# A change to a kernel

A Trainium2 kernel in raw Bass. Each change is traced through the code before it is run; then its result is given, and at the end why.

## The inputs

From the reference program:

~~~python
D_MODEL = 1024
BATCH = 1
SEQ = 256
DEPTH = 2
HEAD_DIM = 64
ROPE_THETA = 10000.0
NORM_EPS = 1e-6
Q_BLOCK = 128
NEG_INF = -1e30
NSA_Q_HEADS = 8
NSA_KV_HEADS = 2
NSA_GROUP = NSA_Q_HEADS // NSA_KV_HEADS
N_BRANCH = 3
CMP_LEN = 32
CMP_STRIDE = 16
CMP_HIDDEN = 256
SLC_LEN = 64
SLC_TOPN = 16
WIN_LEN = 512
FORCE_BONUS = 1e4
DIL_PAIRS = ((128, 1), (512, 4), (2048, 16))
DIL_N_GROUPS = len(DIL_PAIRS)
DIL_HEADS_PER_GROUP = 4
DIL_SLOT_HEADS = DIL_N_GROUPS * DIL_HEADS_PER_GROUP
DIL_MAX_WINDOW = max(w for w, _ in DIL_PAIRS)
SB_HEADS = D_MODEL // HEAD_DIM
D_FF = 2816
CONV_WIDTH = 3
NSA_Q_COLS = NSA_Q_HEADS * HEAD_DIM
NSA_KV_COLS = 2 * N_BRANCH * NSA_KV_HEADS * HEAD_DIM
NSA_GATE_COLS = NSA_Q_HEADS * N_BRANCH
DIL_COLS = 3 * DIL_SLOT_HEADS * HEAD_DIM
EVEN_IN = NSA_Q_COLS + NSA_KV_COLS + NSA_GATE_COLS + DIL_COLS
EVEN_OUT = NSA_Q_HEADS * HEAD_DIM + DIL_HEADS_PER_GROUP * HEAD_DIM
ODD_IN = 3 * SB_HEADS * HEAD_DIM
ODD_OUT = SB_HEADS * HEAD_DIM
def setup_inputs(seed: int = 0) -> dict:
    key = jax.random.key(seed)
    ks = jax.random.split(key, 13)
    n_even = (DEPTH + 1) // 2
    n_odd = DEPTH // 2
    f32 = jnp.float32
    def w(k, shape, fan_in):
        return jax.random.normal(k, shape, f32) * fan_in ** -0.5
    return {
        'x': jax.random.normal(ks[0], (BATCH, SEQ, D_MODEL), f32),
        'norm_g': 1.0 + 0.05 * jax.random.normal(ks[1], (DEPTH, 4, D_MODEL), f32),
        'even_w_in': w(ks[2], (n_even, D_MODEL, EVEN_IN), D_MODEL),
        'even_w_out': w(ks[3], (n_even, EVEN_OUT, D_MODEL), EVEN_OUT),
        'cmp_pe': 0.02 * jax.random.normal(ks[4], (n_even, 2, CMP_LEN, HEAD_DIM), f32),
        'cmp_w1': w(ks[5], (n_even, 2, CMP_LEN * HEAD_DIM, CMP_HIDDEN), CMP_LEN * HEAD_DIM),
        'cmp_w2': w(ks[6], (n_even, 2, CMP_HIDDEN, HEAD_DIM), CMP_HIDDEN),
        'odd_w_in': w(ks[7], (n_odd, D_MODEL, ODD_IN), D_MODEL),
        'odd_w_out': w(ks[8], (n_odd, ODD_OUT, D_MODEL), ODD_OUT),
        'ffn_w_up': w(ks[9], (DEPTH, D_MODEL, 2 * D_FF), D_MODEL),
        'ffn_conv_w': w(ks[10], (DEPTH, CONV_WIDTH, 2 * D_FF), CONV_WIDTH),
        'ffn_conv_b': 0.02 * jax.random.normal(ks[11], (DEPTH, 2 * D_FF), f32),
        'ffn_w_down': w(ks[12], (DEPTH, D_FF, D_MODEL), D_FF),
    }
def setup_inputs(seed=0):
    import zlib
    import numpy as np
    out = dict(_drawn_inputs(seed))
    spreads = {}
    factors = {}
    for name, (base, spread) in spreads.items():
        noise = np.random.default_rng([zlib.crc32(name.encode()), seed]).standard_normal(out[name].shape)
        drawn = base * np.exp(spread * noise) if base else spread * noise
        out[name] = jnp.asarray(drawn.astype(out[name].dtype))
    for name, factor in factors.items():
        out[name] = (out[name] * factor).astype(out[name].dtype)
    return out
~~~

## The kernel

This version passes the check below. Parts that the changes do not touch are left out, as marked.

~~~python
from contextlib import ExitStack
import numpy as np
import concourse.bass as bass
from concourse import mybir
F32 = mybir.dt.float32
F32R = mybir.dt.float32r
BF16 = mybir.dt.bfloat16
U32 = mybir.dt.uint32
ALU = mybir.AluOpType
ACT = mybir.ActivationFunctionType
AX = mybir.AxisListType
P = 128
SEQ = 256
TT = SEQ // P
D = 1024
KT = D // P
HD = 64
EPS = 1e-6
NEG = -1e30
NSA_HEADS = 8
NSA_G = 2
NSA_PER = NSA_HEADS // NSA_G
BRANCH = 3
CMP_LEN = 32
CMP_STRIDE = 16
NC = (SEQ - CMP_LEN) // CMP_STRIDE + 1
CPAD = 32
NCP = 16
CM = P // NCP
CMP_H = 256
CKT = CMP_LEN * HD // P
DIL = (1, 4, 16)
DIL_WINDOW = (128, 512, 2048)
NG = len(DIL)
SLOTS = 4
D_FF = 2816
FT = D_FF // P
TAPS = 3
SB_HEADS = 16
SCALE = HD ** -0.5
BLK = 512
UNIT = 4 * BLK
RING = 4
LOOK = 2
UP_CHUNKS = 2 * FT * P // BLK
EVEN_KT = (NSA_HEADS + SLOTS) * HD // P
STAGES = [("in0", 7 * 2 + 4), ("out0", 2 * EVEN_KT // 4), ("up0", UP_CHUNKS * 2), ("down0", 2 * FT // 4),
          ("in1", 6 * 2), ("out1", 2 * KT // 4), ("up1", UP_CHUNKS * 2), ("down1", 2 * FT // 4)]
FIRST_UNIT = {}
NUNITS = 0
for _name, _n in STAGES:
    FIRST_UNIT[_name] = NUNITS
    NUNITS += _n
TQ, TDQ, TDK, TSLC, TWIN = 0, 4, 10, 16, 17
V_KC, V_VC, V_SLC, V_WIN, V_DIL = 0, 128, 256, 384, 512
TABLES, LATE = 3, 6
def build(nc, x, weights, wgate, cmpw2, pe2, gpre, gpost, convw, rope, ropec, cmask, rows, masks, identf, tri,
          out):
    ctx = ExitStack()
    with ctx:
        def sem(name):
            return ctx.enter_context(nc.semaphore(name))
        def sb(name, shape, dt=F32, c=ctx):
            return c.enter_context(nc.sbuf_tensor(name, shape, dt))
        h = sb("h", [P, TT, D])
        xn = sb("xn", [P, TT, D])
        xhi = sb("xhi", [P, KT, SEQ], F32R)
        xlo = sb("xlo", [P, KT, SEQ], F32R)
        raw = sb("raw", [P, RING, UNIT])
        whi = sb("whi", [P, RING, UNIT], F32R)
        wlo = sb("wlo", [P, RING, UNIT], F32R)
        c_gpre = sb("c_gpre", [P, D])
        c_gpost = sb("c_gpost", [P, D])
# ... lines 74 to 103 left out
        b = a.enter_context(ExitStack())
        t12 = sb("t12", [P, 2, TT, BLK], F32, b)
        mask_f = t12[:, 0, :, :].rearrange("p t (m c) -> p (t m) c", c=SEQ)
        c_wg = sb("c_wg", [P, KT, NSA_HEADS * BRANCH], F32, b)
        x2 = sb("x2", [P, 4, P], F32, b)
        gatesT = x2[0:2 * CPAD, 0:2, :].rearrange("p k c -> p (k c)")
# ... lines 110 to 131 left out
        ps = ctx.enter_context(nc.psum_tensor("ps", [P, 8, BLK], F32))
# ... lines 133 to 137 left out
        out_done = sem("out_done")
        raw_in = [sem(f"raw_in{s}") for s in range(RING)]
        first_in = [sem(f"first_in{i}") for i in range(4)]
        first_hi, first_lo = sem("first_hi"), sem("first_lo")
        hi_done, lo_done, unit_used = sem("hi_done"), sem("lo_done"), sem("unit_used")
        half_set, mask_cast = sem("half_set"), sem("mask_cast")
        pre_sq, pre_ms, pre_rstd, pre_xn, pre_tr, pre_hi, pre_lo = (
            sem("pre_" + s) for s in ("sq", "ms", "rstd", "xn", "tr", "hi", "lo"))
        y_done = [sem(f"y_done{t}") for t in range(TT)]
        post_sq, post_ms, post_rstd, post_yg, post_h = (
# ... lines 148 to 165 left out
        sb_z, sb_absd, sb_exp1, sb_ln, sb_spd, sb_sph, sb_spl, sb_cum, sb_prob, sb_pv, sb_ohi, sb_olo = (
            sem("sb_" + s) for s in ("z", "absd", "exp1", "ln", "spd", "sph", "spl", "cum", "prob", "pv", "ohi", "olo"))
        up_tok, up_staged, up_turned, up_ident, up_tap1, up_free, up_gelu, up_hf, up_hi, up_lo = (
            sem("up_" + s) for s in ("tok", "staged", "turned", "ident", "tap1", "free", "gelu", "hf", "hi", "lo"))
        EVEN_STEPS = [("unit", 0, 0), ("unit", 0, 1), ("gate",), ("unit", 1, 0), ("gateT",), ("x2T",), ("unit", 1, 1),
# ... lines 171 to 175 left out
        ODD_STEPS = [("unit", c, half) for c in range(6) for half in range(2)]
        ODD_TILE = {1: 0, 2: SB_HEADS // 2, 3: 4, 4: SB_HEADS // 2 + 4}
        EVEN_ACT = 3
        EVEN_ROT = 5
        ITEMS = [("dil", j, t) for j in range(SLOTS) for t in range(TT)] + \
                [("nsa", i, t) for i in range(NSA_PER) for t in range(TT)]
        NI = len(ITEMS)
        TURNS = [n for n, (kind, j, t) in enumerate(ITEMS) if t == TT - 1 and (kind == "nsa" or j % 2)]
        PC_TURN, PC_VALUES = 2, (4, 6)
        SPLIT_AT = (14, 15, 16, 17)
        NP = SB_HEADS // 2
        def sb_bank(n):
            return 2 * ((n + 2) % 3)
        def s_half(n):
            return 4 * (n % 2)
        NSA0 = SLOTS // 2
        TILE_OF = [j // 2 if kind == "dil" else NSA0 + j for kind, j, _ in ITEMS]
        def turns_before(n):
            return sum(1 for m in TURNS if m < n)
        def wide_before(n):
            return sum(1 for m in range(n) if ITEMS[m][2])
        def ends(steps, first):
            u, found = first, {}
            for step in steps:
                if step[0] in ("unit", "cmp1"):
                    u += 1
                    if step[2] == 1:
                        found[step[:2]] = u
            return found
        EVEN_END, ODD_END = ends(EVEN_STEPS, FIRST_UNIT["in0"]), ends(ODD_STEPS, FIRST_UNIT["in1"])
        TILE_MAJOR = [(c, t) for t in range(TT) for c in range(2)]
        HALF_MAJOR = [(c, t) for c in range(2) for t in range(TT)]
        Y_ORDER = [TILE_MAJOR, HALF_MAJOR, HALF_MAJOR, HALF_MAJOR]
        Y_BANK = (0, 4, 2, 4)
        T_BANK = (4, 4, 0, 0)
        UP_BANK = (4, 6)
        HALVED = 2
        def uhalf(i):
            return slice(i * UNIT // 2, (i + 1) * UNIT // 2)
        def colhalf(c):
            return slice(c * BLK, (c + 1) * BLK)
        def maps_of(n):
            return NG if ITEMS[n][0] == "dil" else 4
        block = ctx.enter_context(nc.Block())
        @block.sync
        def _(sp):
            sp.dma_start(h[:, 0, :], x[0:P, :]).then_inc(x_in[0], 16)
            for u in range(HALVED):
                for i in range(2):
                    sp.dma_start(raw[:, u, uhalf(i)], weights[u, :, uhalf(i)]).then_inc(first_in[2 * u + i], 16)
            sp.dma_start(h[:, 1, :], x[P:2 * P, :]).then_inc(x_in[1], 16)
            for u in range(HALVED, RING):
                sp.dma_start(raw[:, u, :], weights[u]).then_inc(raw_in[u], 16)
            for signal, dst, src in ((wg_in, c_wg[:], wgate), (tables_in, mask_f, masks), (tables_in, c_rope[:], rope),
                                     (tables_in, c_pe2[:], pe2), (late_in, c_w2[:], cmpw2),
                                     (late_in, c_ropec[:], ropec), (late_in, c_cmask[:], cmask),
                                     (late_in, c_rows[:], rows), (late_in, c_tri[:], tri), (late_in, c_conv[:], convw)):
                sp.dma_start(dst, src).then_inc(signal, 16)
            rounds = (NUNITS - RING) // RING
            with sp.Fori(0, rounds) as i:
                for s in range(RING):
                    sp.wait_ge(lo_done, RING * i + (s + 1))
                    sp.dma_start(raw[:, s, :], weights[bass.ds(RING * i + (RING + s), 1)]
                                 .rearrange("u p n -> (u p) n")).then_inc(raw_in[s], 16)
            for u in range(RING + rounds * RING, NUNITS):
                sp.wait_ge(lo_done, u - RING + 1)
                sp.dma_start(raw[:, u % RING, :], weights[u]).then_inc(raw_in[u % RING], 16)
            for t in range(TT):
                for c in range(2):
                    sp.wait_ge(post_h, 2 * (3 * TT + t) + c + 1)
                    sp.dma_start(out[t * P:(t + 1) * P, colhalf(c)], h[:, t, colhalf(c)]).then_inc(out_done, 16)
            sp.wait_ge(out_done, 16 * 2 * TT)
        @block.scalar
        def _(act):
            def load_gain(dst, src, p, signal):
                act.dma_start(dst[:], src[p:p + 1, :].partition_broadcast(P)
                              .rearrange("p a n -> p (a n)")).then_inc(signal, 16)
# ... lines 253 to 255 left out
            def split(slot, at, wait_used):
                act.wait_ge(raw_in[slot], 16 * (at[1] - (1 if slot < HALVED else 0)))
                if wait_used:
                    act.wait_ge(unit_used, at[0] - (RING - 1))
                act.copy(whi[:, slot, :], raw[:, slot, :]).then_inc(hi_done, 1)
            def split_half(u, i):
                slot = u % RING
                if u < HALVED:
                    act.wait_ge(first_in[2 * u + i], 16)
                elif i == 0:
                    act.wait_ge(raw_in[slot], 16 * (u // RING + 1 - (1 if slot < HALVED else 0)))
                    act.wait_ge(unit_used, u - (RING - 1))
                act.copy(whi[:, slot, uhalf(i)], raw[:, slot, uhalf(i)]).then_inc(hi_done if i else first_hi, 1)
            def split_ahead(u):
                v = u + LOOK
                if v < NUNITS:
                    split(v % RING, (v, v // RING + 1), v >= RING)
            def squares(p, t):
                for c in range(2):
                    if p == 0:
                        act.wait_ge(x_in[t], 16)
                    else:
                        act.wait_ge(post_h, 2 * ((p - 1) * TT + t) + c + 1)
                    act.activation(xn[:, t, colhalf(c)], h[:, t, colhalf(c)], ACT.Square, scale=D ** -0.5,
                                   accum_out=meanh[:, 0, t, c:c + 1]).then_inc(pre_sq, 1)
            def pre(p):
                squares(p, 0)
                post_squares(p - 1, 1)
                pre_his(p, 0)
                squares(p, 1)
                pre_his(p, 1)
                if p < 3:
                    next_gpre(p)
                load_gain(c_gpost, gpost, p, gpost_in)
            def next_gpre(p):
                act.wait_ge(pre_xn, 2 * TT * (p + 1))
                load_gain(c_gpre, gpre, p + 1, gpre_in)
            def pre_his(p, t):
                for c in range(2):
                    act.wait_ge(pre_tr, 2 * (p * TT + t) + c + 1)
                    act.copy(xhi[:, 4 * c:4 * c + 4, t * P:(t + 1) * P],
                             ps[:, T_BANK[p] + 2 * t + c, :].rearrange("p (k c) -> p k c", c=P)).then_inc(pre_hi, 1)
            def post_squares(p, part):
                order = Y_ORDER[p]
                cut = 2 if p == 0 else 3
                for c, t in order[:cut] if part == 0 else order[cut:]:
                    act.wait_ge(y_done[t], 2 * p + c + 1)
                    act.activation(xn[:, t, colhalf(c)], ps[:, Y_BANK[p] + 2 * t + c, :], ACT.Square,
                                   scale=D ** -0.5, accum_out=meanh[:, 1, t, c:c + 1]).then_inc(post_sq, 1)
            def plain_stage(name, ahead=0):
                for u in range(FIRST_UNIT[name] + ahead, FIRST_UNIT[name] + dict(STAGES)[name]):
                    split_ahead(u)
            squares(0, 0)
            split_half(0, 0)
            pre_his(0, 0)
            split_half(0, 1)
            split_half(1, 0)
            split_half(1, 1)
            squares(0, 1)
            pre_his(0, 1)
            next_gpre(0)
            load_gain(c_gpost, gpost, 0, gpost_in)
            def it_probs(n):
                kind, _, t = ITEMS[n]
                s, w, o, v = n % 2, P * (t + 1), s_half(n), n % 4
                act.wait_ge(it_max, n + 1)
                if n >= 2:
                    act.wait_ge(it_turned, n - 1)
                if kind == "dil":
                    act.activation(probs[:, s, 0:NG * w].rearrange("p (m c) -> p m c", c=w),
                                   psh[:, o:o + NG, 0:w], ACT.Exp, bias=stat[:, v, 0:1],
                                   accum_out=stat[:, v, 4:5]).then_inc(it_exp, 1)
                else:
                    for m in range(4):
                        act.activation(probs[:, s, m * w:(m + 1) * w], psh[:, o + m, 0:w], ACT.Exp,
                                       bias=stat[:, v, m:m + 1], accum_out=stat[:, v, 4 + m:5 + m]).then_inc(it_exp, 1)
            def it_turned_out(n):
                k = min(BLK, maps_of(n) * (ITEMS[n][2] + 1) * P)
                act.wait_ge(it_turned, n + 1)
                if n >= 2:
                    act.wait_ge(it_pv, n - 1)
                act.copy(probsT[:, n % 2, 0:k], ps[:, 4, 0:k]).then_inc(it_pT0, 1)
            def it_hi(n):
                act.wait_ge(ot_turned, turns_before(n) + 1)
                act.copy(xhi[:, TILE_OF[n], :], ps[:, 6 + n % 2, SEQ:2 * SEQ]).then_inc(ot_hi, 1)
            u = FIRST_UNIT["in0"]
            for step in EVEN_STEPS:
                if step[0] in ("unit", "cmp1"):
# ... lines 344 to 349 left out
                elif step == ("unit", 0, 1):
                    act.wait_ge(unit_used, EVEN_END["unit", 0])
                    for t in range(TT):
                        src = ps[:, t, 0:4 * HD].rearrange("p (k d) -> p k d", d=HD).unsqueeze(2)
                        act.copy(xn[:, 0, t * BLK:(t + 1) * BLK].rearrange("p (k e d) -> p k e d", e=2, d=HD),
                                 src.to_broadcast([P, 4, 2, HD]))
                    act.copy(vbuf[:, :, V_SLC:BLK], ps[:, 0:2, V_SLC:BLK]).then_inc(in_free_act, 1)
                elif step == ("gate",):
                    act.wait_ge(gate_ready, 1)
# ... lines 359 to 371 left out
                elif step[0] == "turn":
                    c = step[1]
                    n = 2 if c == 5 else 4
                    act.wait_ge(turned, c)
                    act.copy(qkT[:, 4 * (c - 1):4 * (c - 1) + n, :], psh[:, 8:8 + n, :]).then_inc(turned_out, 1)
# ... lines 377 to 392 left out
            for n in range(NI + 2):
# ... lines 394 to 402 left out
                if n in SPLIT_AT:
                    k = SPLIT_AT.index(n)
                    split_half(FIRST_UNIT["out0"] + LOOK + k // 2, k % 2)
            plain_stage("out0", 2)
            post_squares(0, 0)
            def ffn(layer):
                pre(2 * layer + 1)
                act.wait_ge(late_in, 16 * LATE)
                act.preload_act_table_set("gelu_apprx_tanh_and_others")
                u0, k0 = FIRST_UNIT[f"up{layer}"], layer * UP_CHUNKS
                def identities(par, at, cofs):
                    act.wait_ge(unit_used, u0 + 2 + 2 * at)
                    for bank in range(2):
                        for m in (2 * bank, 2 * bank + 1):
                            act.activation(conv[:, par, m, :], psh[:, 4 * par + m, :], ACT.Identity,
                                           scale=c_conv[:, bass.ds(cofs + (4 * m + 2), 1)],
                                           bias=c_conv[:, bass.ds(cofs + (4 * m + 3), 1)]).then_inc(up_ident, 1)
                def gelu(par, at):
                    act.wait_ge(up_free, 1 + k0 + 1 + at)
                    act.activation(act_g[:, par], conv[:, par, 0:2, :], ACT.Gelu_apprx_tanh).then_inc(up_gelu, 1)
                def hidden_hi(par, at, tile):
                    act.wait_ge(up_hf, 1 + k0 + 1 + at)
                    act.copy(hid_hi[:, tile, :], hidf[:, par]).then_inc(up_hi, 1)
                split_ahead(u0)
                act.wait_ge(up_tok, layer + 1)
                act.copy(xn[:, 0, 0:BLK], ps[:, UP_BANK[layer], :]).then_inc(up_staged, 1)
                split_ahead(u0 + 1)
                act.wait_ge(unit_used, u0 + 2)
                act.copy(xn[:, 1, 0:BLK], ps[:, UP_BANK[layer] + 1, :]).then_inc(up_staged, 1)
                act.wait_ge(up_turned, layer + 1)
                identities(0, 0, layer * UP_CHUNKS * 16)
                with act.Fori(0, (UP_CHUNKS - 1) // 2) as i:
                    for j in range(2):
                        par = (1 + j) % 2
                        for half in range(2):
                            v = u0 + 2 + 2 * j + half + LOOK
                            split(v % RING, (4 * i + v, i + (v // RING + 1)), True)
                        gelu(1 - par, 2 * i + j)
                        if j == 0:
                            act.wait_ge(up_hf, 1 + k0 + 2 * i)
                        else:
                            act.wait_ge(up_hf, 1 + k0 + 2 * i + 1)
                        identities(par, 2 * i + (1 + j), (2 * i + (1 + j)) * 16 + layer * UP_CHUNKS * 16)
                        hidden_hi(1 - par, 2 * i + j, bass.ds(4 * i + 2 * j, 2))
                last = UP_CHUNKS - 1
                split_ahead(FIRST_UNIT[f"down{layer}"])
                gelu(last % 2, last)
                hidden_hi(last % 2, last, slice(2 * last, 2 * last + 2))
# ... lines 451 to 453 left out
            def sb_soft(n):
                s = n % 3
                act.wait_ge(sb_absd, n + 1)
                act.activation(sb_sp[:, s], sb_sp[:, s], ACT.Exp).then_inc(sb_exp1, 1)
                act.wait_ge(sb_exp1, n + 1)
                act.activation(sb_sp[:, s], sb_sp[:, s], ACT.Ln, bias=1.0).then_inc(sb_ln, 1)
            def sb_soft_hi(n):
                act.wait_ge(sb_spd, n + 1)
                if n >= 2:
                    act.wait_ge(sb_cum, 2 * (n - 1))
                act.copy(sb_sphi[:, n % 2], sb_sp[:, n % 3]).then_inc(sb_sph, 1)
            def sb_weights(n):
                if n >= 2:
                    act.wait_ge(sb_pv, n - 1)
                for hd in range(2):
                    act.wait_ge(sb_cum, 2 * n + hd + 1)
                    act.activation(sb_a[:, n % 2, hd], ps[:, sb_bank(n) + hd, 0:384], ACT.Exp).then_inc(sb_prob, 1)
            def sb_hi(n):
                act.wait_ge(sb_pv, n + 1)
                act.copy(xhi[:, n, :], ps[:, 6 + n % 2, 0:SEQ]).then_inc(sb_ohi, 1)
            pre(2)
            u = FIRST_UNIT["in1"]
            for step in ODD_STEPS:
                if step[0] == "unit":
# ... lines 478 to 482 left out
                    if step[2] == 1:
# ... lines 484 to 487 left out
                        if c in (0, 5):
                            act.wait_ge(unit_used, ODD_END["unit", c])
                            act.copy(vbuf[:, :, (c // 5) * BLK:(c // 5 + 1) * BLK],
                                     ps[:, 2 * (c % 2):2 * (c % 2) + 2, :]).then_inc(in_free_act, 1)
            for n in range(NP + 1):
# ... lines 493 to 505 left out
        def _(dve):
            def split(slot, at):
                dve.wait_ge(hi_done, at + 1)
                dve.tensor_tensor(wlo[:, slot, :], raw[:, slot, :], whi[:, slot, :].bitcast(F32),
                                  ALU.subtract).then_inc(lo_done, 1)
            def split_half(u, i):
                slot = u % RING
                before = u if u < HALVED else HALVED + u - (FIRST_UNIT["out0"] + LOOK)
                if i == 0:
                    dve.wait_ge(first_hi, before + 1)
                else:
                    dve.wait_ge(hi_done, u + 1)
                    dve.wait_ge(first_lo, before + 1)
                dve.tensor_tensor(wlo[:, slot, uhalf(i)], raw[:, slot, uhalf(i)], whi[:, slot, uhalf(i)].bitcast(F32),
                                  ALU.subtract).then_inc(lo_done if i else first_lo, 1)
            def split_ahead(u):
                v = u + LOOK
                if v < NUNITS:
                    split(v % RING, v)
            def pre_ms_of(p, t):
                dve.wait_ge(pre_sq, 2 * (p * TT + t + 1))
                dve.tensor_scalar(ms[:, 0, t:t + 1], meanh[:, 0, t, 0:1], meanh[:, 0, t, 1:2], EPS, ALU.add,
                                  ALU.add).then_inc(pre_ms, 1)
            def pre_normed(p, t):
                dve.wait_ge(gpre_in, 16 * (p + 1))
                dve.wait_ge(pre_rstd, p * TT + t + 1)
                for c in range(2):
                    dve.scalar_tensor_tensor(xn[:, t, colhalf(c)], h[:, t, colhalf(c)], rstd[:, 0, t:t + 1],
                                             c_gpre[:, colhalf(c)], ALU.mult, ALU.mult).then_inc(pre_xn, 1)
            def pre_los(p, t, halves=range(2)):
                tok = slice(t * P, (t + 1) * P)
                for c in halves:
                    dve.wait_ge(pre_hi, 2 * (p * TT + t) + c + 1)
                    dve.tensor_tensor(xlo[:, 4 * c:4 * c + 4, tok],
                                      ps[:, T_BANK[p] + 2 * t + c, :].rearrange("p (k c) -> p k c", c=P),
                                      xhi[:, 4 * c:4 * c + 4, tok].bitcast(F32), ALU.subtract).then_inc(pre_lo, 1)
            def post_gain(p, c, t):
                dve.wait_ge(post_sq, 4 * p + Y_ORDER[p].index((c, t)) + 1)
                dve.tensor_tensor(xn[:, t, colhalf(c)], ps[:, Y_BANK[p] + 2 * t + c, :], c_gpost[:, colhalf(c)],
                                  ALU.mult).then_inc(post_yg, 1)
            def post_ms_of(p, t):
                dve.wait_ge(post_sq, 4 * p + Y_ORDER[p].index((1, t)) + 1)
                dve.tensor_scalar(ms[:, 1, t:t + 1], meanh[:, 1, t, 0:1], meanh[:, 1, t, 1:2], EPS, ALU.add,
                                  ALU.add).then_inc(post_ms, 1)
            def post_residual(p, t):
                dve.wait_ge(post_yg, 2 * TT * p + (2 * t + 2 if Y_ORDER[p] is TILE_MAJOR else TT + t + 1))
                dve.wait_ge(post_rstd, TT * p + t + 1)
                for c in range(2):
                    dve.scalar_tensor_tensor(h[:, t, colhalf(c)], xn[:, t, colhalf(c)], rstd[:, 1, t:t + 1],
                                             h[:, t, colhalf(c)], ALU.mult, ALU.add).then_inc(post_h, 1)
            def junction(p):
                dve.wait_ge(gpost_in, 16 * (p + 1))
                post_gain(p, 0, 0)
                if Y_ORDER[p] is HALF_MAJOR:
                    post_gain(p, 0, 1)
                post_ms_of(p, 0)
                post_gain(p, 1, 0)
                post_residual(p, 0)
                if p < 3:
                    pre_ms_of(p + 1, 0)
                    pre_normed(p + 1, 0)
                if Y_ORDER[p] is TILE_MAJOR:
                    post_gain(p, 0, 1)
                post_ms_of(p, 1)
                if Y_ORDER[p] is HALF_MAJOR:
                    post_gain(p, 1, 1)
                if p < 3:
                    pre_los(p + 1, 0, (0,))
                if Y_ORDER[p] is TILE_MAJOR:
                    post_gain(p, 1, 1)
                if p < 3:
                    pre_los(p + 1, 0, (1,))
# ... lines 578 to 592 left out
            def rotate(c):
                bank = 2 * (c % 2)
                dve.wait_ge(unit_used, EVEN_END["unit", c])
                if c >= 2:
                    dve.wait_ge(staged, TT * (c - 1))
                parts = {1: [(0, 8, 0)], 2: [(0, 8, 0)], 3: [(0, 4, 0), (4, 8, 1)], 4: [(0, 8, 1)], 5: [(0, 4, 1)]}[c]
                for t in range(TT):
                    src = ps[:, bank + t, :].rearrange("p (h d) -> p h d", d=HD)
                    t1 = t12[:, 0, t, :].rearrange("p (h d) -> p h d", d=HD)
                    t2 = t12[:, 1, t, :].rearrange("p (h d) -> p h d", d=HD)
# ... lines 603 to 612 left out
                    ins.then_inc(rope_parts, 1)
            u = FIRST_UNIT["in0"]
            for step in EVEN_STEPS:
                if step[0] in ("unit", "cmp1"):
                    split_ahead(u)
                    u += 1
                if step == ("unit", 0, 0):
                    dve.wait_ge(wg_done, 1)
                    dve.tensor_tensor(wg_parts[:, :, CPAD:CPAD + NSA_HEADS * BRANCH], c_wg[:],
                                      wg_parts[:, :, 0:NSA_HEADS * BRANCH].bitcast(F32), ALU.subtract).then_inc(wg_done, 1)
                elif step[0] == "unit" and step[2] == 1 and 1 <= step[1] <= 5:
                    if step[1] == 1:
                        dve.wait_ge(tables_in, 16 * TABLES)
# ... lines 626 to 710 left out
            def it_maxima(n):
                kind, _, t = ITEMS[n]
                s, w, o, m = n % 4, P * (t + 1), s_half(n), maps_of(n)
                dve.wait_ge(it_scores, n + 1)
                if kind == "dil":
                    dve.tensor_reduce(stat[:, s, 0:1], psh[:, o:o + m, 0:w], AX.XY, ALU.max,
                                      negate=True).then_inc(it_max, 1)
                else:
                    dve.tensor_reduce(stat[:, s, 0:4], psh[:, o:o + 4, 0:w], AX.X, ALU.max,
                                      negate=True).then_inc(it_max, 1)
            def it_turned_out(n):
                if ITEMS[n][2] == 0:
                    return
                k = maps_of(n) * 2 * P
                dve.wait_ge(it_turned, n + 1)
                if n >= 2:
                    dve.wait_ge(it_pv, n - 1)
                dve.tensor_copy(probsT[:, n % 2, BLK:k], ps[:, 5, 0:k - BLK]).then_inc(it_pT1, 1)
            exps = [sum(1 if ITEMS[k][0] == "dil" else 4 for k in range(n + 1)) for n in range(NI)]
            done = {"coef": 0, "o": 0}
# ... lines 731 to 763 left out
            def it_lo(n):
                tile = TILE_OF[n]
                dve.wait_ge(ot_hi, turns_before(n) + 1)
                dve.tensor_tensor(xlo[:, tile, :], ps[:, 6 + n % 2, SEQ:2 * SEQ], xhi[:, tile, :].bitcast(F32),
                                  ALU.subtract).then_inc(ot_lo, 1)
# ... lines 769 to 771 left out
            for n in range(NI + 2):
# ... lines 773 to 779 left out
                elif n in PC_VALUES:
                    t = PC_VALUES.index(n)
                    dve.wait_ge(oc_ready, t + 1)
                    dve.tensor_copy(xn[:, t, NSA0 * P:NSA0 * P + BLK], ps[:, 5, :]).then_inc(oc_out, 1)
                if n - 2 in TURNS:
                    it_lo(n - 2)
# ... lines 786 to 790 left out
            def plain_stage(name, ahead=0):
                for u in range(FIRST_UNIT[name] + ahead, FIRST_UNIT[name] + dict(STAGES)[name]):
                    split_ahead(u)
            plain_stage("out0", 2)
            junction(0)
            def ffn(layer):
                u0, k0 = FIRST_UNIT[f"up{layer}"], layer * UP_CHUNKS
                def taps(par, at, cofs):
                    for bank in range(2):
                        dve.wait_ge(up_ident, 4 * (k0 + at) + 2 * (bank + 1))
                        for m in (2 * bank, 2 * bank + 1):
                            ins = dve.scalar_tensor_tensor(
# ... lines 803 to 805 left out
                    for bank in range(2):
                        dve.wait_ge(up_tap1, 2 * (k0 + at) + (bank + 1))
                        for m in (2 * bank, 2 * bank + 1):
                            ins = dve.scalar_tensor_tensor(
# ... lines 810 to 824 left out
            def sb_minus_abs(n):
                z = ps[:, sb_bank(n):sb_bank(n) + 2, 0:384].bitcast(U32)
                dve.wait_ge(sb_z, n + 1)
                if n >= 3:
                    dve.wait_ge(sb_spl, n - 2)
                dve.tensor_scalar(sb_sp[:, n % 3].bitcast(U32), z, 0x80000000, None, ALU.bitwise_or).then_inc(sb_absd, 1)
            def sb_softplus(n):
                sp = sb_sp[:, n % 3]
                dve.wait_ge(sb_ln, n + 1)
                dve.scalar_tensor_tensor(sp, ps[:, sb_bank(n):sb_bank(n) + 2, 0:384], 0.0, sp, ALU.max,
                                         ALU.add).then_inc(sb_spd, 1)
            def sb_softplus_lo(n):
                dve.wait_ge(sb_sph, n + 1)
                dve.tensor_tensor(sb_splo[:, n % 2], sb_sp[:, n % 3], sb_sphi[:, n % 2].bitcast(F32),
                                  ALU.subtract).then_inc(sb_spl, 1)
            def sb_lo(n):
                dve.wait_ge(sb_ohi, n + 1)
                dve.tensor_tensor(xlo[:, n, :], ps[:, 6 + n % 2, 0:SEQ], xhi[:, n, :].bitcast(F32),
                                  ALU.subtract).then_inc(sb_olo, 1)
            u = FIRST_UNIT["in1"]
            for step in ODD_STEPS:
                if step[0] == "unit":
# ... lines 847 to 852 left out
                    elif step == ("unit", 5, 1):
                        sb_softplus_lo(0)
                    if step[1] in ODD_TILE and step[2] == 1:
                        c = step[1]
                        dve.wait_ge(unit_used, ODD_END["unit", c])
                        b0 = 4 * (c % 2)
                        dve.tensor_scalar(qkT[:, ODD_TILE[c]:ODD_TILE[c] + 4, :], psh[:, b0:b0 + 4, :],
                                          SCALE if c % 2 else 1.0, None, ALU.mult).then_inc(turned_out, 1)
            for n in range(NP + 2):
                if n + 1 < NP:
# ... lines 863 to 875 left out
        def _(pool):
# ... lines 877 to 883 left out
            def power(p, which, t, ready, done):
                pool.wait_ge(ready, TT * p + t + 1)
                pool.tensor_tensor(rstd[:, which, t:t + 1], ms[:, which, t:t + 1], mhalf[:], ALU.pow).then_inc(done, 1)
# ... lines 887 to 898 left out
            for c in range(1, 6):
                n = 256 if c == 5 else 512
                for t in range(TT):
                    pool.wait_ge(rope_parts, TT * (c - 1) + t + 1)
                    if c == 2 and t == 0:
                        pool.wait_ge(x2_turned, 1)
                    if c >= 3 and t == 0:
                        pool.wait_ge(turned, c - 2)
                    pool.tensor_tensor(xn[:, c % 2, t * BLK:t * BLK + n], t12[:, 0, t, 0:n], t12[:, 1, t, 0:n],
                                       ALU.add).then_inc(staged, 1)
            def junction(p):
                for t in range(TT):
                    power(p, 1, t, post_ms, post_rstd)
                    if p < 3:
                        power(p + 1, 0, t, pre_ms, pre_rstd)
# ... lines 914 to 916 left out
                def hidden(par, at, tile):
                    pool.wait_ge(up_gelu, k0 + 1 + at)
                    pool.tensor_tensor(hidf[:, par], act_g[:, par], conv[:, par, 2:4, :], ALU.mult).then_inc(up_hf, 1)
                    pool.wait_ge(up_hi, k0 + 1 + at)
                    pool.tensor_tensor(hid_lo[:, tile, :], hidf[:, par], hid_hi[:, tile, :].bitcast(F32),
                                       ALU.subtract).then_inc(up_lo, 1)
# ... lines 923 to 935 left out
        def _(pe):
            def pre(p, t):
                for c in range(2):
                    pe.wait_ge(pre_xn, 2 * (p * TT + t) + c + 1)
                    for k in range(4 * c, 4 * c + 4):
                        ins = pe.transpose(psq[:, 4 * T_BANK[p] + 8 * t + k, :], xn[:, t, k * P:(k + 1) * P], c_identf[:])
                    ins.then_inc(pre_tr, 1)
            def three(out, s_hi, s_lo, m_hi, m_lo, start, stop, shared=False):
                pe.matmul(out, s_hi, m_hi, start=start, stop=False, skip_group_check=shared)
                pe.matmul(out, s_hi, m_lo, start=False, stop=False, skip_group_check=shared)
                return pe.matmul(out, s_lo, m_hi, start=False, stop=stop, skip_group_check=shared)
            def tile_block(slot, b, kt, ohi, olo, t, out, start, stop):
                cols, tok = slice(b * BLK, (b + 1) * BLK), slice(t * P, (t + 1) * P)
                return three(out, ohi[:, kt, tok], olo[:, kt, tok], whi[:, slot, cols], wlo[:, slot, cols], start, stop)
            def token_block(slot, b, kt, ohi, olo, banks, start, stop):
                for t in range(TT):
                    ins = tile_block(slot, b, kt, ohi, olo, t, ps[:, banks[t], :], start, stop)
                return ins
            def in_unit(u, bank, half):
                slot = u % RING
                pe.wait_ge(lo_done, u + 1)
                for b in range(4):
                    kt = 4 * half + b
                    ins = token_block(slot, b, kt, xhi, xlo, (bank, bank + 1), kt == 0, kt == KT - 1)
                ins.then_inc(unit_used, 1)
            def channel_blocks(slot, par, half):
                for m in range(4):
                    for b in range(4):
                        kt = 4 * half + b
                        cols = slice(b * BLK + m * P, b * BLK + (m + 1) * P)
                        ins = three(psh[:, 4 * par + m, :], whi[:, slot, cols], wlo[:, slot, cols],
                                    xhi[:, kt, :], xlo[:, kt, :], kt == 0 and m % 2 == 0, kt == KT - 1, True)
                ins.then_inc(unit_used, 1)
            def channel_unit(u, par, half):
                pe.wait_ge(lo_done, u + 1)
                channel_blocks(u % RING, par, half)
            def first_units(u0, p, bank=0, tile_ready=None):
                for t in range(TT):
                    for kt in range(KT):
                        u, b = u0 + kt // 4, kt % 4
                        if t == 0 and kt == KT - (2 if p == 0 else 1):
                            pre(p, 1)
                        if b == 0:
                            pe.wait_ge(pre_lo, 2 * (p * TT + t) + kt // 4 + 1)
                            if p > 0:
                                pe.wait_ge(lo_done, u + 1)
                            elif t == 0:
                                pe.wait_ge(first_lo, u + 1)
                        elif b == 2 and p == 0 and t == 0:
                            pe.wait_ge(lo_done, u + 1)
                        ins = tile_block(u % RING, b, kt, xhi, xlo, t, ps[:, bank + t, :], kt == 0, kt == KT - 1)
                        if t == TT - 1 and b == 3:
                            ins.then_inc(unit_used, 1)
                    if t == 0 and tile_ready is not None:
                        ins.then_inc(tile_ready, 1)
            def out_blocks(name, p, kts, ohi, olo, first, last, ready=None, tiles=range(TT)):
                u0, y0 = FIRST_UNIT[name], Y_BANK[p]
                for blk in range(first, last):
                    c, kt, u, b = blk // kts, blk % kts, u0 + blk // 4, blk % 4
                    if b == 0 or blk == first:
                        pe.wait_ge(lo_done, u + 1)
                    if ready is not None and c == 0:
                        ready(kt, tiles)
                    for t in tiles:
                        ins = tile_block(u % RING, b, kt, ohi, olo, t, ps[:, y0 + 2 * t + c, :], kt == 0, kt == kts - 1)
                        if kt == kts - 1:
                            ins.then_inc(y_done[t], 1)
                    if b == 3 and tiles[-1] == TT - 1:
                        if kt == kts - 1:
                            pe.wait_ge(y_done[TT - 1], 2 * p + c + 1)
                            pe.sem_inc(unit_used, 1)
                        else:
                            ins.then_inc(unit_used, 1)
            def out_proj(name, p, kts, ohi, olo, first, ready=None):
                tail = 2 * kts - 8
                out_blocks(name, p, kts, ohi, olo, first, tail, ready)
                for t in range(TT):
                    out_blocks(name, p, kts, ohi, olo, max(first, tail), 2 * kts, ready, (t,))
            pe.wait_ge(ident_in, 16)
            pre(0, 0)
            def it_qk(n):
                kind, j, t = ITEMS[n]
                o, w = s_half(n), P * (t + 1)
                tok = slice(t * P, (t + 1) * P)
                if n >= 2:
                    pe.wait_ge(it_exp, exps[n - 2])
                if n == 2 * SLOTS:
                    pe.wait_ge(turned_out, 5)
                if kind == "dil":
                    for g in range(NG):
                        hd = g * SLOTS + j
                        rows = slice(HD * (hd % 2), HD * (hd % 2) + HD)
                        pe.matmul(psh[:, o + g, 0:w], qkT[rows, TDQ + hd // 2, tok], qkT[rows, TDK + hd // 2, 0:w],
                                  start=g != 1, stop=False, skip_group_check=True)
                    msk = c_mask[:, 0:NG, :] if t else c_mask[:, 0:NG, P:SEQ]
                    pe.matmul(psh[:, o:o + 2, 0:w], c_identb[:], msk[:, 0:2, :], start=False, stop=True,
                              skip_group_check=True)
                    pe.matmul(psh[:, o + 2, 0:w], c_identb[:], msk[:, 2, :], start=False, stop=True,
                              skip_group_check=True).then_inc(it_scores, 1)
                    return
                for g in range(NSA_G):
                    rows = slice(g * HD, (g + 1) * HD)
# ... lines 1038 to 1044 left out
            def it_turn(n):
# ... lines 1046 to 1048 left out
                if n >= 1:
                    pe.wait_ge(it_pT0, n)
                if t and wide_before(n):
                    pe.wait_ge(it_pT1, wide_before(n))
                if n == PC_TURN + 1:
# ... lines 1054 to 1063 left out
            def compressed_turn():
                pe.wait_ge(it_pT1, wide_before(PC_TURN))
                pe.wait_ge(cs_step, 9)
                pe.wait_ge(vc_zero, 2)
                for t in range(TT):
                    ins = pe.transpose(psq[:, 20 + t, :], pcm[:, CM * t:CM * (t + 1), :].rearrange("p m n -> p (m n)"),
                                       c_identf[:])
                ins.then_inc(pc_turned, 1)
            def compressed_values(n):
                pe.wait_ge(it_pT1, wide_before(n))
                pe.wait_ge(pc_out, 1)
                pe.matmul(ps[:, 5, :], pcT[:, PC_VALUES.index(n), :], vc[:].rearrange("p m d -> p (m d)"), start=True,
                          stop=True).then_inc(oc_ready, 1)
            def it_values(n):
                kind, j, t = ITEMS[n]
                s, bank = n % 2, 6 + n % 2
                pe.wait_ge(it_pT0, n + 1)
                if t:
# ... lines 1082 to 1087 left out
                for m in range(maps):
                    if kind == "dil":
                        v0, col = V_DIL + (m * SLOTS + j) * HD, 0
                    else:
                        v0, col = (V_SLC, V_WIN)[m % 2] + (m // 2) * HD, m * HD
                    for kt in range(t + 1):
                        k = m * (t + 1) + kt
                        ins = pe.matmul(ps[:, bank, col:col + HD], probsT[:, s, k * P:(k + 1) * P],
                                        vbuf[:, kt, v0:v0 + HD], start=k == 0, stop=k == maps * (t + 1) - 1,
                                        skip_group_check=True)
                ins.then_inc(it_pv, 1)
            def out_turn(n):
                tile = TILE_OF[n]
                pe.wait_ge(it_o, outs[n])
                for t in range(TT):
                    ins = pe.transpose(psq[:, 4 * (6 + n % 2) + 2 + t, :], xn[:, t, tile * P:(tile + 1) * P], c_identf[:])
                ins.then_inc(ot_turned, 1)
            exps = [sum(1 if ITEMS[k][0] == "dil" else 4 for k in range(n + 1)) for n in range(NI)]
            outs = [sum(1 if ITEMS[k][0] == "dil" else 2 for k in range(n + 1)) for n in range(NI)]
            u = FIRST_UNIT["in0"]
            for step in EVEN_STEPS:
                if step == ("unit", 6, 1):
                    pe.wait_ge(in_free_act, EVEN_ACT - 1)
                    it_qk(1)
                if step[0] == "unit":
                    c, half = step[1:]
                    if c >= 2 and half == 0:
                        if c == 2:
                            pe.wait_ge(in_free_act, 1)
                        else:
                            pe.wait_ge(rope_parts, TT * (c - 2))
                    if c == 6:
# ... lines 1120 to 1165 left out
                elif step[0] == "cmp1":
                    kind, half = step[1:]
                    if half == 0:
                        pe.wait_ge(xb_split, 1)
                        pe.wait_ge(xb_pad, 1)
                    pe.wait_ge(lo_done, u + 1)
                    for b in range(8):
                        kt = 8 * half + b
# ... lines 1174 to 1224 left out
            def operand(kt, tiles):
                n = max(m for m in TURNS if TILE_OF[m] == kt)
                pe.wait_ge(ot_lo, turns_before(n) + 1)
# ... lines 1228 to 1233 left out
            def ffn(layer):
                pre(2 * layer + 1, 0)
                u0, k0 = FIRST_UNIT[f"up{layer}"], layer * UP_CHUNKS
                def up_chunk(par, slots, at):
                    for half in range(2):
                        pe.wait_ge(lo_done, at[half] + 1)
                        channel_blocks(slots[half], par, half)
                first_units(u0, 2 * layer + 1, UP_BANK[layer], up_tok)
# ... lines 1242 to 1270 left out
            def sb_sums(n):
                s = sb_bank(n)
                pe.wait_ge(sb_spl, n + 1)
                for hd in range(2):
                    for part in (sb_sphi, sb_splo):
                        pe.matmul(ps[:, s + hd, 0:384], tri_r[:, 0, :], part[:, n % 2, hd, :], start=False, stop=False,
                                  skip_group_check=True)
                        ins = pe.matmul(ps[:, s + hd, P:SEQ], tri_r[:, 1, :], part[:, n % 2, hd, SEQ:SEQ + P],
                                        start=False, stop=part is sb_splo, skip_group_check=True)
                    ins.then_inc(sb_cum, 1)
            def sb_values(n):
                if n >= 2:
                    pe.wait_ge(sb_olo, n - 1)
                for hd in range(2):
                    pe.wait_ge(sb_prob, 2 * n + hd + 1)
                    v0 = (2 * n + hd) * HD
                    o = ps[HD * hd:HD * hd + HD, 6 + n % 2, :]
                    pe.matmul(o[:, 0:SEQ], vbuf[:, 0, v0:v0 + HD], sb_a[:, n % 2, hd, 0:SEQ], start=True, stop=False)
                    ins = pe.matmul(o[:, P:SEQ], vbuf[:, 1, v0:v0 + HD], sb_a[:, n % 2, hd, SEQ:SEQ + P], start=False,
                                    stop=True)
                ins.then_inc(sb_pv, 1)
            pre(2, 0)
            u = FIRST_UNIT["in1"]
            for step in ODD_STEPS:
                if step[0] == "unit":
                    c, half = step[1:]
                    if c == 5:
                        pe.wait_ge(turned_out, EVEN_ROT + (2 if half == 0 else 4))
                        sb_scores(half)
                    if c >= 2 and half == 0:
# ... lines 1301 to 1311 left out
            def pairs(kt, tiles):
                pe.wait_ge(sb_olo, kt + 1)
# ... lines 1314 to 1332 left out
def lay_out(x, norm_g, even_w_in, even_w_out, cmp_pe, cmp_w1, cmp_w2, odd_w_in, odd_w_out, ffn_w_up, ffn_conv_w,
            ffn_conv_b, ffn_w_down):
    f32 = np.float32
    def blocks_in(w):
        k, n = w.shape
        v = w.reshape(k // (4 * P), 4, P, n // BLK, BLK)
        return v.transpose(3, 0, 2, 1, 4).reshape(-1, P, UNIT)
    def blocks_out(w):
        k, n = w.shape
        v = w.reshape(k // P, P, n // BLK, BLK).transpose(2, 0, 1, 3).reshape(-1, 4, P, BLK)
        return v.transpose(0, 2, 1, 3).reshape(-1, P, UNIT)
# ... lines 1344 to 1358 left out
    def up(layer):
        v = ffn_w_up[layer].reshape(D, 2, UP_CHUNKS, 2 * P).transpose(0, 2, 1, 3).reshape(D, 2 * D_FF)
        return blocks_in(v)
# ... lines 1362 to 1372 left out
    def rotary(pos):
        inv = np.power(f32(10000.0), -np.arange(HD // 2, dtype=f32) / f32(HD // 2)).astype(f32)
        ang = pos.astype(f32)[:, None] * inv[None, :]
        cos, sin = np.cos(ang), np.sin(ang)
        return np.stack([np.concatenate([cos, cos], 1), np.concatenate([-sin, sin], 1)])
# ... lines 1378 to 1380 left out
    ropec = np.tile(rotary(ends), (1, 2, 1)).transpose(1, 0, 2)
# ... lines 1382 to 1396 left out
def kernel(**inputs):
    import concourse.bacc as bacc
    from concourse.bass_utils import run_bass_kernel_spmd
    arrays = lay_out(**{n: np.asarray(v) for n, v in inputs.items()})
    nc = bacc.Bacc("TRN2", target_bir_lowering=False, num_devices=1)
    args = {n: nc.dram_tensor(f"in_{n}", v.shape, mybir.dt.from_np(v.dtype), kind="ExternalInput").ap()
            for n, v in arrays.items()}
    out = nc.dram_tensor("out_0", (SEQ, D), F32, kind="ExternalOutput").ap()
    build(nc, out=out, **args)
    r = run_bass_kernel_spmd(nc, [{f"in_{n}": v for n, v in arrays.items()}], core_ids=[0])
    return r.results[0]["out_0"].reshape(1, SEQ, D)
~~~

## The check

Each version is built for the chip and then run in the instruction-level simulator with its race detector on. The run must end, and the outputs must be finite and agree with the reference within bounds. A version can fail by a data race, a semaphore race, a deadlock, NaN or inf, wrong values, a read of memory that it has not written, or a refusal by the build. The simulator fills memory that was never written with NaN and refuses most reads of bytes that still belong to an earlier tile.

## Change 1, to the kernel above

~~~diff
--- before.py
+++ after.py
@@ -206,9 +206,10 @@
         TILE_MAJOR = [(c, t) for t in range(TT) for c in range(2)]
         HALF_MAJOR = [(c, t) for c in range(2) for t in range(TT)]
         Y_ORDER = [TILE_MAJOR, HALF_MAJOR, HALF_MAJOR, HALF_MAJOR]
-        Y_BANK = (0, 4, 2, 4)
-        T_BANK = (4, 4, 0, 0)
-        UP_BANK = (4, 6)
+        T_BANK = (4, 4, 2, 0)
+        UP_BANK = (2, 6)
+        def y_bank(p, t, c):
+            return 2 * (1 - t) + c if p == 0 else (4, 2, 4)[p - 1] + 2 * t + c
         HALVED = 2
         def uhalf(i):
             return slice(i * UNIT // 2, (i + 1) * UNIT // 2)
@@ -300,7 +301,7 @@
                 cut = 2 if p == 0 else 3
                 for c, t in order[:cut] if part == 0 else order[cut:]:
                     act.wait_ge(y_done[t], 2 * p + c + 1)
-                    act.activation(xn[:, t, colhalf(c)], ps[:, Y_BANK[p] + 2 * t + c, :], ACT.Square,
+                    act.activation(xn[:, t, colhalf(c)], ps[:, y_bank(p, t, c), :], ACT.Square,
                                    scale=D ** -0.5, accum_out=meanh[:, 1, t, c:c + 1]).then_inc(post_sq, 1)
             def plain_stage(name, ahead=0):
                 for u in range(FIRST_UNIT[name] + ahead, FIRST_UNIT[name] + dict(STAGES)[name]):
@@ -541,7 +542,7 @@
                                       xhi[:, 4 * c:4 * c + 4, tok].bitcast(F32), ALU.subtract).then_inc(pre_lo, 1)
             def post_gain(p, c, t):
                 dve.wait_ge(post_sq, 4 * p + Y_ORDER[p].index((c, t)) + 1)
-                dve.tensor_tensor(xn[:, t, colhalf(c)], ps[:, Y_BANK[p] + 2 * t + c, :], c_gpost[:, colhalf(c)],
+                dve.tensor_tensor(xn[:, t, colhalf(c)], ps[:, y_bank(p, t, c), :], c_gpost[:, colhalf(c)],
                                   ALU.mult).then_inc(post_yg, 1)
             def post_ms_of(p, t):
                 dve.wait_ge(post_sq, 4 * p + Y_ORDER[p].index((1, t)) + 1)
@@ -970,26 +971,40 @@
                 pe.wait_ge(lo_done, u + 1)
                 channel_blocks(u % RING, par, half)
             def first_units(u0, p, bank=0, tile_ready=None):
+                def products(x, w, u, blocks, t):
+                    for b in blocks:
+                        kt = 4 * (u - u0) + b
+                        ins = pe.matmul(ps[:, bank + t, :], x[:, kt, t * P:(t + 1) * P],
+                                        w[:, u % RING, b * BLK:(b + 1) * BLK], start=kt == 0 and x is xhi and w is whi,
+                                        stop=kt == KT - 1 and x is xlo)
+                    return ins
                 for t in range(TT):
-                    for kt in range(KT):
-                        u, b = u0 + kt // 4, kt % 4
-                        if t == 0 and kt == KT - (2 if p == 0 else 1):
+                    for i in range(2):
+                        u = u0 + i
+                        pe.wait_ge(pre_hi, 2 * (p * TT + t) + i + 1)
+                        if p == 0 and t == 0:
+                            pe.wait_ge(first_hi, u + 1)
+                            products(xhi, whi, u, (0, 1), t)
+                            pe.wait_ge(first_lo, u + 1)
+                            products(xhi, wlo, u, (0, 1), t)
+                            pe.wait_ge(hi_done, u + 1)
+                            products(xhi, whi, u, (2, 3), t)
+                            pe.wait_ge(lo_done, u + 1)
+                            products(xhi, wlo, u, (2, 3), t)
+                        else:
+                            pe.wait_ge(lo_done, u + 1)
+                            products(xhi, whi, u, range(4), t)
+                            products(xhi, wlo, u, range(4), t)
+                        if t == 0 and i == 1:
                             pre(p, 1)
-                        if b == 0:
-                            pe.wait_ge(pre_lo, 2 * (p * TT + t) + kt // 4 + 1)
-                            if p > 0:
-                                pe.wait_ge(lo_done, u + 1)
-                            elif t == 0:
-                                pe.wait_ge(first_lo, u + 1)
-                        elif b == 2 and p == 0 and t == 0:
-                            pe.wait_ge(lo_done, u + 1)
-                        ins = tile_block(u % RING, b, kt, xhi, xlo, t, ps[:, bank + t, :], kt == 0, kt == KT - 1)
-                        if t == TT - 1 and b == 3:
+                        pe.wait_ge(pre_lo, 2 * (p * TT + t) + i + 1)
+                        ins = products(xlo, whi, u, range(4), t)
+                        if t == TT - 1:
                             ins.then_inc(unit_used, 1)
                     if t == 0 and tile_ready is not None:
                         ins.then_inc(tile_ready, 1)
             def out_blocks(name, p, kts, ohi, olo, first, last, ready=None, tiles=range(TT)):
-                u0, y0 = FIRST_UNIT[name], Y_BANK[p]
+                u0 = FIRST_UNIT[name]
                 for blk in range(first, last):
                     c, kt, u, b = blk // kts, blk % kts, u0 + blk // 4, blk % 4
                     if b == 0 or blk == first:
@@ -997,7 +1012,7 @@
                     if ready is not None and c == 0:
                         ready(kt, tiles)
                     for t in tiles:
-                        ins = tile_block(u % RING, b, kt, ohi, olo, t, ps[:, y0 + 2 * t + c, :], kt == 0, kt == kts - 1)
+                        ins = tile_block(u % RING, b, kt, ohi, olo, t, ps[:, y_bank(p, t, c), :], kt == 0, kt == kts - 1)
                         if kt == kts - 1:
                             ins.then_inc(y_done[t], 1)
                     if b == 3 and tiles[-1] == TT - 1:
~~~

### Trace

1. The hunks, in order.
 - Constants: `Y_BANK` goes and `y_bank(p, t, c)` comes. p=0 becomes tile 0 in banks 2,3 and tile 1 in banks 0,1; the other p keep 4, 2, 4. `T_BANK[2]` goes from 0 to 2, `UP_BANK[0]` from 4 to 2.
 - `post_squares` (ACT) and `post_gain` (DVE) read through `y_bank`.
 - `first_units` (PE) is regrouped into hi·hi, hi·lo, lo·hi per half. It gains waits on `pre_hi`, `first_hi`, `hi_done` and moves `pre(p, 1)`.
 - `out_blocks` writes through `y_bank`.

2. Are the new names complete? The printed uses of `Y_BANK` are three, and each is replaced. `(4, 2, 4)[p - 1]` gives p=1: 4, p=2: 2, p=3: 4, the old values. For p=0, `2 * (1 - t) + c` gives (t0: 2,3) and (t1: 0,1). Writer and both readers use one function, so data and address agree.

3. Is the accumulation in `products` right? For p=0, t=0, i=0: hi·hi on kt 0,1 starts with kt=0 (`start` true once), then hi·lo on 0,1, hi·hi on 2,3, hi·lo on 2,3, lo·hi on 0..3. With i=1 kt runs 4..7, and the last matmul, kt=7 with `x is xlo`, carries `stop`. Every pair of the old `three` occurs once: 3 × 8 = 24 matmuls. `x is xhi and w is whi` keeps kt=0 from starting again in hi·lo or lo·hi. One start per bank means the cleared bits are never lost. The transposes of `pre(p, 1)` fall between matmuls of an open group, so their bank matters: for p=0..3 tile 1 goes to banks 6-7, 6-7, 4-5, 2-3, against groups in 0, 2, 0, 6. The Trainium skill's PSUM page makes `first_mm` clear only the bank containing the output, so the open group survives. The operand types are those that `three` used.

4. Are the operands ready when read? For p=0, t=0, i=0: `pre_hi` ≥ 1 covers xhi k-tiles 0..3; `first_hi` ≥ 1 covers the first half of whi slot 0; `first_lo` ≥ 1 its wlo; `hi_done` ≥ 1 and `lo_done` ≥ 1 the second half. For i=1 the values are 2 throughout, and ACT issues `split_half(1, 0)` and `(1, 1)` to reach them. For t=1, `pre_hi` ≥ 3 then 4, and `pre_lo` the same. For p=1, t=1, i=1 both need 2·3+2 = 8, the total after two tiles. With p>0 `lo_done` ≥ u+1 implies the hi copy, since DVE waits `hi_done`. All producers of each of these semaphores sit on one engine, so no count here is ambiguous. These closures rest on the printed waits.

5. Is there now a bank collision, since hi products start before DVE has finished `pre_los`? The old code waited for `pre_lo` before writing.
 - p=0: PE writes banks 0,1; transposes and their readers use 4..7.
 - p=1: PE writes 2,3; transposes use 4..7.
 - p=2, with the default bank 0, as ACT's later copy of unit chunk 0 from banks 0,1 indicates: PE writes 0,1; transposes use 2..5.
 - p=3: PE writes 6,7; transposes use 0..3.
 None overlap. With the old `UP_BANK[0]` or `T_BANK[2]` they would have, which accounts for both new constants.

6. Is y overwritten before it is read? For p=1, tile 0 products go to bank 2 and tile 1 to bank 3, which hold y(0) of tile 0. `pre_hi` for p=1 follows `pre_tr`, then `pre_xn`, then `post_residual(0, 0)`, which waits `post_yg` ≥ 2 for both gains. Each gain waits for its square. So ACT and DVE have left banks 2,3. Tile 1 of y(0), banks 0,1, may still be read while PE writes 2, a different bank.
 The up stage then uses banks 0,1 for chunk 0. Anything PE issues after `first_units` comes after its tile 1 wait on `pre_hi`, hence after `post_residual(0, 1)`; banks 0,1 are read out by then.

7. p=2: `pre(2, 0)` writes banks 2,3, outside y(1)'s 4..7. `pre(2, 1)` writes 4,5, holding y(1) tile 0. It waits for `pre_xn` of tile 1, and DVE issues both gains of tile 0 before `post_residual(p, 0)`, ahead of that. ACT's squares precede the gains by `post_sq`. The following input chunk uses banks 2,3; `first_units` has waited for both tile 0 `pre_lo` counts by then. The later scores in 4,5 come after the tile 1 counts. p=3: `pre(3, 1)` enters banks 2,3, y(2) tile 0, closed by the same order.

8. Do banks 2,3 clash in the up stage? `up_tok` lets ACT copy bank 2 while PE writes bank 3; the second copy waits `unit_used` ≥ u0+2. Odd chunks write `psh[:, 4 * par + m, :]` with par=1, which is banks 2,3. Could PE begin chunk 1 before ACT has staged both? The transposes of the staged tiles need both `up_staged` increments, so if they precede chunk 1 the bank is free. Their place is in lines 1242 to 1270 of `ffn`, left out. ACT's own order, staging then `up_turned` then the loop that begins with par=1, suggests the transposes come first. This is the open spot.

9. Does moving `pre(p, 1)` make a cycle? It now comes before the `pre_lo` wait of half 1. Its `pre_xn` comes from DVE. In `junction`, both `pre_los(p + 1, 0, …)` calls precede tile 1's residual in the printed order and need only `pre_hi` of tile 0, so they do not need the moved transposes. For p=0, PE now needs `lo_done` ≥ 2 before those transposes, formerly only `first_lo` ≥ 2. ACT issues all four halves before `squares(0, 1)`. DVE would block only if it put `pre_los(0, 1)` ahead of `split_half(1, 1)`; its opening order is in left-out lines 578 to 592. ACT's order makes the safe arrangement likely.

10. Are slots released safely? `unit_used` rises once for i=0 and once for i=1 at t=1, each on the last xlo·whi matmul. The Trainium skill's TensorE page says matmuls complete in program order, so all earlier reads of that slot are done. `up_tok` sits on tile 0's final matmul, which has no other increment.

11. Does the p=0 tile swap disturb attention's banks during out0? Items' scores use banks 0,1 for even n and 2,3 for odd n. A block with both tiles writes banks {0,2} for c=0 and {1,3} for c=1, as before, in swapped order inside the block. Only a left-out call with a single tile before the last exp would notice. The single-tile tail, blocks 16 to 23, continues c=1 groups already open.

12. No certain fault appears. The riskiest new access is early hi products beside DVE's `pre_los`, closed by `T_BANK = (4, 4, 2, 0)` against output banks 0, 2, 0, 6. Doubt remains over the left-out order around chunk 1 (a bank race) and DVE's opening (a hang). The forecast is a pass.

Verdict before the run: it passes the check (chance of passing: 82 in 100).

### Result

The version passed the check. It also gave the right result on a Trainium2 chip.

## Why change 1 passed

A near version failed with a data race:

~~~text
PsumBankConflict: PSUM bank conflict (core 0): PE WRITE(ps) and the earlier DVE READ(ps) both use PSUM bank 4, partitions 0-31, and nothing orders them: the earlier instruction is DVE instruction #213 and engine PE is only synchronized with DVE instructions through #210.
Prior Instruction I-1528 : DVE TensorTensor wait:S[pre_hi]>=5 out=[dt.float32r@xlo_set:[[2048, 128], [256, 4], [1, 128]]] in=[dt.float32@ps_set+2048:[[4096, 128], [1, 512]], dt.float32@xhi_set:[[2048, 128], [256, 4], [1, 128]]] op=AluOpType.subtract  update:S[pre_lo]++1
[cut]
~~~

From that version to this one:

~~~diff
--- before.py
+++ after.py
@@ -207,7 +207,8 @@
         HALF_MAJOR = [(c, t) for c in range(2) for t in range(TT)]
         Y_ORDER = [TILE_MAJOR, HALF_MAJOR, HALF_MAJOR, HALF_MAJOR]
-        Y_BANK = (0, 4, 2, 4)
-        T_BANK = (4, 4, 0, 0)
-        UP_BANK = (4, 6)
+        T_BANK = (4, 4, 2, 0)
+        UP_BANK = (2, 6)
+        def y_bank(p, t, c):
+            return 2 * (1 - t) + c if p == 0 else (4, 2, 4)[p - 1] + 2 * t + c
         HALVED = 2
         def uhalf(i):
@@ -301,5 +302,5 @@
                 for c, t in order[:cut] if part == 0 else order[cut:]:
                     act.wait_ge(y_done[t], 2 * p + c + 1)
-                    act.activation(xn[:, t, colhalf(c)], ps[:, Y_BANK[p] + 2 * t + c, :], ACT.Square,
+                    act.activation(xn[:, t, colhalf(c)], ps[:, y_bank(p, t, c), :], ACT.Square,
                                    scale=D ** -0.5, accum_out=meanh[:, 1, t, c:c + 1]).then_inc(post_sq, 1)
             def plain_stage(name, ahead=0):
@@ -542,5 +543,5 @@
             def post_gain(p, c, t):
                 dve.wait_ge(post_sq, 4 * p + Y_ORDER[p].index((c, t)) + 1)
-                dve.tensor_tensor(xn[:, t, colhalf(c)], ps[:, Y_BANK[p] + 2 * t + c, :], c_gpost[:, colhalf(c)],
+                dve.tensor_tensor(xn[:, t, colhalf(c)], ps[:, y_bank(p, t, c), :], c_gpost[:, colhalf(c)],
                                   ALU.mult).then_inc(post_yg, 1)
             def post_ms_of(p, t):
@@ -1004,5 +1005,5 @@
                         ins.then_inc(tile_ready, 1)
             def out_blocks(name, p, kts, ohi, olo, first, last, ready=None, tiles=range(TT)):
-                u0, y0 = FIRST_UNIT[name], Y_BANK[p]
+                u0 = FIRST_UNIT[name]
                 for blk in range(first, last):
                     c, kt, u, b = blk // kts, blk % kts, u0 + blk // 4, blk % 4
@@ -1012,5 +1013,5 @@
                         ready(kt, tiles)
                     for t in tiles:
-                        ins = tile_block(u % RING, b, kt, ohi, olo, t, ps[:, y0 + 2 * t + c, :], kt == 0, kt == kts - 1)
+                        ins = tile_block(u % RING, b, kt, ohi, olo, t, ps[:, y_bank(p, t, c), :], kt == 0, kt == kts - 1)
                         if kt == kts - 1:
                             ins.then_inc(y_done[t], 1)
~~~

The near version broke in layer 0's up stage. `first_units` now waits on `pre_hi` and on the weights, no longer on `pre_lo`, before its hi products, so PE can write while DVE's `pre_los` still reads the transposes. `T_BANK` puts the transposes for p=1 in banks 4 to 7; `UP_BANK = (2, 6)` puts the products in banks 2 and 3.

The near version keeps `UP_BANK = (4, 6)`. Its message names a DVE subtract with `wait:S[pre_hi]>=5` reading `ps_set+2048`. That is `2 * (p * TT + t) + c + 1` at p=1, t=0, c=0, and 2048/512 gives bank 4. The PE instruction is not printed; it is likely the first `products(xhi, whi, ...)` of tile 0 into bank 4. The starting kernel had the same banks, protected by `pe.wait_ge(pre_lo, ...)` before each half's products.

Moving to bank 2 needs tile 0's y there: `2 * (1 - t) + c` does that, and `pre_hi` ≥ 5 follows both tile 0 gains through `post_residual`. `T_BANK[2] = 2` separates p=2 in the same way, products in 0 and 1 (that variant alone: not run).

The deciding rule is the PSUM page's, which the message enforces: two engines on one bank and quadrant must be ordered.

The trace in hindsight. The forecast was right. Step 5 decided it, naming the old `UP_BANK[0]` as colliding, which the near run shows; step 6 closes the partner risk, y(0) in banks 2 and 3.

Step 11 is false: "blocks 16 to 23, continues c=1 groups already open". For p=0, `EVEN_KT` is 6, so there are 12 blocks and `tail` is 4: the tail is blocks 4 to 11 (if `first` is at most 4), blocks 4 and 5 are c=0, and c=1 starts at block 6, inside the tail.

Steps 8 and 9 left the order around chunk 1 and DVE's opening to left-out lines; the pass shows no race or hang there. Step 6 also leans on the partly omitted `junction`.

To carry over. When a wait is weakened so that PE starts before DVE has finished reading, check the PSUM banks of the new early writes against every read the old wait covered, and then check what the replacement banks still hold.
